# A change to a kernel

A Trainium2 kernel in Tile. Each change is traced through the code before it is run; then its result is given, and at the end why.

## The inputs

From the reference program:

~~~python
D_MODEL = 1024
BATCH = 1
SEQ = 2048
DEPTH = 2
DEC_BATCH = 1
DEC_SEQ = 512
PAST_LEN = 128
HEAD_DIM = 64
N_HEADS = D_MODEL // HEAD_DIM
N_KV_HEADS = N_HEADS // 4
GROUP = N_HEADS // N_KV_HEADS
ATTN_WIDTH = N_HEADS * HEAD_DIM
KV_WIDTH = N_KV_HEADS * HEAD_DIM
ATTN_IN_WIDTH = 2 * ATTN_WIDTH + 2 * KV_WIDTH
WINDOW = 128
BLOCK = 128
NUM_BUCKETS = 32
MAX_DISTANCE = 128
N_FGROUPS = 4
FGROUP_CH = D_MODEL // N_FGROUPS
FOURIER_WIDTH = D_MODEL
RMS_EPS = 1e-6
N_MIXERS = 2
N_ATTN_LAYERS = (DEPTH + 1) // 2
N_FOURIER_LAYERS = DEPTH // 2
kernel_name = "hybrid_window_gqa_fnet_encoder"
_drawn_inputs = setup_inputs
def setup_inputs(seed: int = 0) -> dict:
    key = jax.random.key(seed)
    ks = jax.random.split(key, 12)
    f32 = jnp.float32
    return {
        "x_prompt": jax.random.normal(ks[0], (BATCH, SEQ, D_MODEL), f32),
        "x_sample": jax.random.normal(ks[1], (DEC_BATCH, DEC_SEQ, D_MODEL), f32),
        "rel_bias": 0.5 * jax.random.normal(ks[2], (NUM_BUCKETS, N_HEADS), f32),
        "attn_norm": 1.0 + 0.02 * jax.random.normal(ks[3], (N_ATTN_LAYERS, D_MODEL), f32),
        "attn_w_in": jax.random.normal(ks[4], (N_ATTN_LAYERS, D_MODEL, ATTN_IN_WIDTH), f32) * D_MODEL ** -0.5,
        "attn_w_out": jax.random.normal(ks[5], (N_ATTN_LAYERS, ATTN_WIDTH, D_MODEL), f32) * ATTN_WIDTH ** -0.5,
        "attn_sink": 0.5 * jax.random.normal(ks[6], (N_ATTN_LAYERS, N_HEADS), f32),
        "fourier_norm": 1.0 + 0.02 * jax.random.normal(ks[7], (N_FOURIER_LAYERS, D_MODEL), f32),
        "fourier_w_gate": jax.random.normal(ks[8], (N_FOURIER_LAYERS, D_MODEL, FOURIER_WIDTH), f32) * D_MODEL ** -0.5,
        "fourier_w_out": jax.random.normal(ks[9], (N_FOURIER_LAYERS, FOURIER_WIDTH, D_MODEL), f32) * FOURIER_WIDTH ** -0.5,
        "final_norm": 1.0 + 0.02 * jax.random.normal(ks[10], (D_MODEL,), f32),
    }
def setup_inputs(seed=0):
    import zlib
    import numpy as np
    out = dict(_drawn_inputs(seed))
    spreads = {}
    factors = {'attn_norm': 8.0, 'attn_sink': 8.0, 'fourier_norm': 36.032, 'final_norm': 8.532}
    for name, (base, spread) in spreads.items():
        noise = np.random.default_rng([zlib.crc32(name.encode()), seed]).standard_normal(out[name].shape)
        drawn = base * np.exp(spread * noise) if base else spread * noise
        out[name] = __import__('jax').numpy.asarray(drawn.astype(out[name].dtype))
    for name, factor in factors.items():
        out[name] = (out[name] * factor).astype(out[name].dtype)
    return out
~~~

## The kernel

This version passes the check below. Parts that the changes do not touch are left out, as marked.

~~~python
import math
from collections import namedtuple
from contextlib import ExitStack
import concourse.bass as bass
from concourse import mybir
from concourse.masks import make_identity
from concourse._compat import with_exitstack
F32 = mybir.dt.float32
F32R = mybir.dt.float32r
BF16 = mybir.dt.bfloat16
I32 = mybir.dt.int32
AF = mybir.ActivationFunctionType
ALU = mybir.AluOpType
PSUM = bass.MemoryType.PSUM
ISSUE = mybir.DependencyInfo(mybir.DependencyClass.NoSync, mybir.DependencyReason.DATA)
DRAM = bass.MemoryType.DRAM
P = 128
D = 1024
SEQ = 2048
DEC = 512
T = SEQ + DEC
KD = D // P
# ... lines 23 to 27 left out
LINE = 512
LATE = (8, 9)
AGAIN = (0, 10, 11, 12)
CH = 512
CHUNKS = [(2048, SEQ, T), (0, 0, SEQ), (512, 0, SEQ), (1024, 0, SEQ), (1536, 0, SEQ)]
# ... lines 33 to 37 left out
):
    nc = tc.nc
    PE, ACT, DVE, POOL, SP = nc.tensor, nc.scalar, nc.vector, nc.gpsimd, nc.sync
    cpool = ctx.enter_context(tc.tile_pool(name="cpool", bufs=1))
    main = ctx.enter_context(tc.tile_pool(name="main", bufs=1))
    xp = ctx.enter_context(tc.tile_pool(name="xp", bufs=1))
    wstack = ctx.enter_context(ExitStack())
# ... lines 45 to 51 stand in the diff
    POOL.memset(mhalf, -0.5)
    g0s = cpool.tile([P, KD], F32, name="g0s")
    x1d = dram.tile([T, D], F32, name="x1d")
    s2d = [dram.tile([n, D], F32, name=f"s2d{i}") for i, n in enumerate((SEQ, DEC))]
# ... lines 56 to 64 left out
    def bank(name):
        if turning:
            return two_banks(name)[:, 0]
        return banks[-1].tile([P, 512], F32, tag="bank", name=name)
    turning = []
    def two_banks(name):
        return turning[0].tile([P, 2, 512], F32, tag="two", name=name)
# ... lines 72 to 87 left out
        return main.tile(shape, dtype, align_bytes=LINE, tag="hT", bufs=8, name=name)
    def inv_rms(ss, n, name, place=lambda ins: None):
        inv = main.tile([P, 8], F32, tag="inv", bufs=2, name=name)
# ... lines 91 to 93 left out
    def matmul3(out, a, b, start, stop, more=False, behind=None):
        for i, j in ((0, 0), (0, 1), (1, 0)):
            ins = pe(PE.matmul(out, a[i], b[j], start=start and i + j == 0, stop=stop and i == 1, skip_group_check=more))
            after(ins, behind)
        return ins
    def fetch_w(n, name, late=None):
        w32 = stage[late is not None or n > 19 or n in (6, 7, 18, 19)](f"w32{name}")
        load = SP.dma_start(w32, w_in[n] if n < 20 else w_out[(n - 20) // 4, (n - 20) % 4])
        if late:
            after(load, late)
        last_fetch[0] = load
        return w32
    def load_w(c, n, name, lo_engine=None, late=None, w32=None):
# ... lines 107 to 126 left out
        if late or n not in LATE + AGAIN:
# ... lines 128 to 130 left out
    def after(ins, anchor):
        if anchor is not None:
            tc.add_manual_dep(ins.ins, anchor.ins.name, ISSUE, reason="issue order")
    def seq(engine, ins):
        after(ins, chain.get(engine))
        chain[engine] = ins
        return ins
    def pe(ins):
        return seq(PE, ins) if PE in chain else ins
# ... lines 140 to 146 stand in the diff
                tok, lo_t, hi_t = CHUNKS[c]
                nt = min(640, hi_t - tok) // P
                ss = main.tile([P, 8], F32, tag="ss", bufs=2, name=f"ss{c}")
                xs = []
                def one(i):
# ... lines 152 to 157 left out
                    while len(xs) < min(nt, i + (2 if c > 1 else 1)):
                        t = len(xs)
                        xs.append(xtile([P, D], F32, f"xs{c}_{t}"))
                        after(SP.dma_start(xs[t], x[tok + t * P : tok + (t + 1) * P, :]), last_exp[0] or last_x[0])
# ... lines 162 to 181 stand in the diff
                n = min(640, hi_t - tok)
                hs, halo = [], []
                for k in range(KD):
                    if invb is None:
# ... lines 186 to 204 left out
                    if n > CH:
# ... lines 206 to 210 left out
                        )
# ... lines 212 to 221 stand in the diff
                    turned = PE.transpose(gp, g0r, ident[:KD, :KD])
                    after(turned, warm)
                elif i > WARM // 2:
# ... lines 225 to 251 left out
            def bias_rows():
# ... lines 253 to 259 left out
                ohr = ap.tile([33, 512], F32R, tag="tmp", bufs=2, name="ohr")
# ... lines 261 to 267 stand in the diff
                DVE.tensor_copy(brow, bp[:NH])
                POOL.dma_start(rowd, brow)
                sk = ap.tile([P, NH], F32, tag="sk", name="sk")
# ... lines 271 to 279 stand in the diff
            kall = ap.tile([P, 4, 2, 768], F32R, align_bytes=LINE, name="kwin")
            kwin = [kall[:, g] for g in range(4)]
            vblk = {}
            last_exp, last_evac, last_mul, last_lo = [None], [None], [None], [None]
            def scaled(ps, invb, name):
                if invb is not None:
                    DVE.tensor_tensor(ps, ps, invb[:, :CH], ALU.mult)
                return ps
            def kv_proj(c, hs, halo, norms=None, early=None):
# ... lines 289 to 305 left out
                wk = early or [load_w(c, 8 + t, f"k{c}_{t}", DVE) for t in range(2)]
                def wslice(w, k, c0, n):
                    hi, lo = w[k // 4]
                    ks = slice((k % 4) * 256 + c0, (k % 4) * 256 + c0 + n)
# ... lines 310 to 321 stand in the diff
                    ACT.copy(kh, ps)
                wv = []
                if norms is not None:
                    wv.append(load_w(c, 10, f"v{c}_0", DVE))
                    steps = norms()
# ... lines 327 to 331 left out
                else:
                    for t in range(2):
                        evac_k(t, kps[t], n, own0 + P)
                wv += [load_w(c, 10 + t, f"v{c}_{t}", DVE) for t in range(len(wv), 2)]
                blocks = [(hs, own0 + i * P, (tok + own0) // P + i) for i in range(n // P)]
                if halo:
# ... lines 338 to 351 stand in the diff
                        sc = 0.5
                        if inv is not None:
# ... lines 354 to 356 left out
                        DVE.scalar_tensor_tensor(v[:, :, 1, :], vp, sc, f32(v[:, :, 0, :]), ALU.mult, ALU.subtract)
                        vblk[b] = v
                if norms is not None:
# ... lines 360 to 411 stand in the diff
                st = {}
                def start(behind=None):
                    bt = ap.tile([P, 2, 386], F32, tag="bias", bufs=2, name=f"b{c}_{p}")
                    load = SP.dma_start(
# ... lines 416 to 423 left out
                def sinks():
# ... lines 425 to 429 left out
                    elif not c:
                        after(ends, last_inv[0])
                def span(b):
                    gb = tok // P + b
# ... lines 434 to 459 stand in the diff
                        scale=1.0, scalar=3.0e38, op0=ALU.add, op1=ALU.min, accum_out=s[:, 386:387],
                    ))
                def exps(b, j):
                    e0, e1 = edges(b)
                    s = st[b, j]
                    last_exp[0] = seq(ACT, ACT.activation(
                        s[:, e0:e1], s[:, e0:e1], AF.Exp, bias=s[:, 386:387], scale=-1.0, accum_out=s[:, 387:388]
                    ))
                def divide(b, j, act):
# ... lines 469 to 476 left out
                    else:
                        seq(DVE, DVE.tensor_scalar(s[:, ks], s[:, ks], den, None, ALU.mult, ALU.add, accum_out=s[:, 386:387]))
                def transp(b, second):
                    gb, k0, k1 = span(b)
# ... lines 481 to 490 stand in the diff
                                rows = slice(64 * h, 64 * h + 64)
                                pe(PE.transpose(
                                    ps[h][:, kb, j, :], ss[j][rows, 1 + kb * P : 1 + (kb + 1) * P], ident[rows, rows]
# ... lines 494 to 533 stand in the diff
                        up = seq(ACT, ACT.copy(hi, o))
                        low = eng.tensor_tensor(lo, o, f32(hi), ALU.subtract)
                        if eng is DVE:
# ... lines 537 to 540 left out
                def width(b):
                    gb, k0, k1 = span(b)
                    return k1 - k0
# ... lines 544 to 563 stand in the diff
                    if place is None:
                        place = main.tile([P, 512], F32, tag="xr", bufs=3, name=f"xr{c}_{half}_{i}")
                    load = load_q.dma_start(place, x[tok + i * P : tok + (i + 1) * P, half * 512 : half * 512 + 512])
# ... lines 567 to 571 left out
                    t = ap.tile([P, 6, 512], F32, align_bytes=LINE, tag="pt", bufs=1, name=f"xrl{c}")
# ... lines 573 to 575 left out
                def evac(half):
                    if inner and half == 0:
                        places()
                    for i in range(4):
                        if inner:
# ... lines 581 to 597 stand in the diff
                    cs = slice(i * 256, i * 256 + 256)
                    after(POOL.tensor_tensor(out[:, cs], a[:, cs], b[:, cs], op), last_lo[0])
            def gate_sums(k):
                rows = []
                def load():
                    for r in (2 * k, 2 * k + 1):
                        t = xtile([P, 2, 512], F32, f"w32g{r}")
                        src = w_gate[:, r // 2, :, (r % 2) * 512 : (r % 2) * 512 + 512]
                        after(SP.dma_start(t, src.rearrange("h p c -> p h c")), last_exp[0])
                        rows.append(t)
# ... lines 608 to 625 left out
                def load():
                    for r in (k, k + 4):
                        t = xtile([P, 2, 512], F32, f"w32e{r}")
                        src = w_fout[:, r // 2, :, (r % 2) * 512 : (r % 2) * 512 + 512]
                        after(SP.dma_start(t, src.rearrange("h p c -> p h c")), last_exp[0])
                        rows.append(t)
# ... lines 632 to 639 left out
                def split(dst, row, half):
                    src = rows[row][:, half]
                    t = xtile([P, 2, 512], F32R, f"e{k}_{row}{half}")
                    seq(ACT, ACT.copy(t[:, 0], src))
                    pieces(t[:, 1], src, f32(t[:, 0]), ALU.subtract)
                    stores.append((f32(dst), f32(t)))
# ... lines 646 to 697 left out
            for c in range(len(CHUNKS)):
# ... lines 699 to 704 left out
                if c:
                    invb0 = kv_proj(c, hs, halo)
                else:
                    invb0 = kv_proj(c, hs, halo, first_norms, early)
                rowd, sk = bias
# ... lines 710 to 737 stand in the diff
                        if i == 24:
                            norm_steps = stats(c + 1)
# ... lines 740 to 746 stand in the diff
                        AHEAD[i]()
                    if c == 0 and i % 8 == 3 and 1 <= i // 8 < 3:
                        load_w(0, LATE[i // 8 - 1], f"late{i // 8}", late=last_exp[0])
                for n in range(17):
                    new = (at[n // 2], 2 * (n % 2)) if n < 16 else None
                    old = (at[(n - 1) // 2], 2 * ((n - 1) % 2)) if n else None
                    order = older = ()
                    if new:
                        order = sorted((new[1], new[1] + 1), key=new[0].width)
# ... lines 756 to 824 stand in the diff
                        op[i]()
                        op[i] = lambda: None
                tail = op
            return tail
# ... lines 829 to 835 stand in the diff
                return fp.tile(shape, dtype, align_bytes=LINE, tag="L", bufs=20, name=name)
            def right(shape, dtype, name):
                return zp.tile(shape, dtype, align_bytes=LINE, tag="R", bufs=16, name=name)
# ... lines 839 to 841 left out
            def split(t, src, lo_engine=DVE, place=lambda key, ins: ins):
                place("act", ACT.copy(t[:, 0], src))
                for cs in (slice(0, 256), slice(256, 512)) if lo_engine is POOL else (slice(0, 512),):
                    place("dve", lo_engine.tensor_tensor(t[:, 1, cs], src[:, cs], f32(t[:, 0, cs]), ALU.subtract))
                return t[:, 0], t[:, 1]
# ... lines 847 to 883 left out
                def __init__(self, n, ts):
                    self.n, self.ts, self.x, self.ps, self.A, self.F, self.S = n, ts, [None, None], {}, {}, {}, {}
                    self.zs = [None, None]
                def load(self, i, queue=SP):
                    t = self.ts[i]
                    self.x[i] = xtile([P, D], F32, f"x1_{t}")
                    queue.dma_start(self.x[i], x1d[t * P : (t + 1) * P, :])
# ... lines 891 to 926 left out
                def parts(self, i):
                    self.S[i] = split(left([P, 2, 512], F32R, f"S{i}_{self.n}"), self.F[i])
# ... lines 929 to 989 left out
            def gates(pr, hooks):
# ... lines 991 to 993 left out
                X = psum2.tile([P, 512], F32, tag="acc", name=f"X{n}")
# ... lines 995 to 998 left out
                    th = main.tile([P, 512], F32, tag="xr", bufs=3, name=f"gt{pr.ts[i]}_{half}")
# ... lines 1000 to 1084 left out
            for i, s in enumerate(tail):
# ... lines 1086 to 1090 left out
                if i in (8, 10):
                    pairs[1].norms((8, 10).index(i) ^ 1)
                if 1 <= i < 9:
                    w, k = split_steps[i - 1]
# ... lines 1095 to 1100 stand in the diff
            def turns1(pr):
# ... lines 1102 to 1161 left out
            gfb = fp.tile([P, D], F32, tag="gb", bufs=1, name="gfb")
# ... lines 1163 to 1242 left out
                def scaled():
                    ins = placed("dve", DVE.scalar_tensor_tensor(x2, x2, inv[:, 0:1], gfb, ALU.mult, ALU.mult))
                    after(ins, last_b[0])
                    after(SP.dma_start(out_rows(r), x2), last_read[0])
# ... lines 1247 to 1274 left out
            class Outs:
                def __init__(self, k1, us):
                    self.n, self.us, self.ps, self.A, self.F, self.S, self.x2 = k1, us, {}, {}, {}, {}, None
                def load(self):
                    self.x2 = [residual(r) for u, r in self.us]
# ... lines 1280 to 1320 left out
                def rest(self):
                    self.halve(3)
                    self.own(1, 1)
                def products(self, hooks, last=False):
# ... lines 1325 to 1347 left out
                    X = psum2.tile([P, 512], F32, tag="acc", name=f"Xo{self.n}")
# ... lines 1349 to 1362 left out
                    else:
                        ya, yb = zt("ya"), zt("yb")
                        weighed = DVE.tensor_tensor(ya, xa, gfb, ALU.mult)
# ... lines 1366 to 1398 left out
                    inv = main.tile([P, 8], F32, tag="inv", bufs=2, name="invl")
# ... lines 1400 to 1443 left out
                def get():
                    s2s.extend(gated(name, r, place) for r, place in zip(tiles, s2_places))
# ... lines 1446 to 1508 left out
            A, S = ALU.add, ALU.subtract
# ... lines 1510 to 1521 left out
            turning.append(es.enter_context(tc.tile_pool(name="psum4", bufs=2, space=PSUM, reuse_waits="tile")))
# ... lines 1523 to 1560 left out
                t = main.tile([P, 512], F32, tag="xr", bufs=3, name=name)
# ... lines 1562 to 1635 left out
    half, exact = 16, 8
# ... lines 1637 to 1646 left out
    def parts(a):
        m, e = np.frexp(a)
        hi = np.ldexp(np.round(m * 4096.0) / 4096.0, e)
        return hi.astype(np.float32), (a - hi).astype(np.float32)
# ... lines 1651 to 1657 left out
    for k1 in range(9):
        th = 2.0 * np.pi * ((n2 * (k1 + 16 * k2)) % SEQ) / SEQ
        cs, sn = parts(np.cos(th)), parts(np.sin(th))
# ... lines 1661 to 1706 left out
~~~

## The check

Each version is built for the chip and then run in the instruction-level simulator with its race detector on. The run must end, and the outputs must be finite and agree with the reference within bounds. A version can fail by a data race, a semaphore race, a deadlock, NaN or inf, wrong values, a read of memory that it has not written, or a refusal by the build. The simulator fills memory that was never written with NaN and refuses most reads of bytes that still belong to an earlier tile. Tile gives a tile its slot at its first write; tiles of one tag take their slots in the order in which the code first writes them, while other ready work may be reordered; a deadlock over slots is found when the kernel is built. The race detector takes semaphore waits and drains, with what follows from them, as order. Queue order serves between TensorE's matmuls and transposes, except in the row-tile case below; on another engine it does not order a compute instruction's write after an earlier compute instruction's read, whatever the distance. It also counts as data races, when nothing orders them, two engines on one PSUM bank and 32-partition quadrant, reads included; two matmuls from different row tiles of one tiling mode into one bank and quadrant; and two Pool instructions in which different Q7 cores both read or both write the same 16 partitions, the cores being counted from each operand's start partition. A wait on an engine's compute instruction covers its earlier compute instructions. Most reads of SBUF or PSUM bytes last written under another tensor's name are refused, padding included.

## Change 1, to the kernel above

~~~diff
--- before.py
+++ after.py
@@ -45,7 +45,9 @@
     wp = wstack.enter_context(tc.tile_pool(name="wp", bufs=1, side="right"))
     dram = ctx.enter_context(tc.tile_pool(name="dram", bufs=1, space=DRAM))
     pstack = ctx.enter_context(ExitStack())
-    banks = [pstack.enter_context(tc.tile_pool(name="psum", bufs=4, space=PSUM))]
+    banks = []
+    pj = pstack.enter_context(tc.tile_pool(name="psum", bufs=1, space=PSUM)).tile([P, 4, 512], F32, name="pj")
+    spt = pstack.enter_context(tc.tile_pool(name="spsum", bufs=1, space=PSUM)).tile([P, 4, 512], F32, name="spt")
     ident = cpool.tile([P, P], F32, name="ident")
     make_identity(nc, ident)
     mhalf = cpool.tile([P, 8], F32, name="mhalf")
@@ -140,7 +142,6 @@
     def attention_phase():
         with ExitStack() as es:
             ap = es.enter_context(tc.tile_pool(name="attn", bufs=1))
-            spsum = es.enter_context(tc.tile_pool(name="spsum", bufs=1, space=PSUM))
             stage.append(lambda name: wp.tile([P, D], F32, align_bytes=LINE, tag="uT", bufs=8, name=name))
             stage.append(lambda name: xtile([P, D], F32, name))
             def stats(c):
@@ -162,20 +163,29 @@
                 return [lambda i=i: one(i) for i in range(nt + 1)] + [
                     lambda: inv_rms(ss, nt, f"inv{c}", lambda ins: seq(DVE, ins) if c > 1 else None)
                 ]
-            def spread(c, inv, place=None):
+            def spread_halves(c, inv):
                 tok, lo_t, hi_t = CHUNKS[c]
                 nt = min(640, hi_t - tok) // P
-                if c:
-                    invb = ap.tile([P, 640], F32, tag="invb", name=f"invb{c}")
-                else:
-                    invb = main.tile([P, 512], F32, tag="xr", bufs=3, name=f"invb{c}")
-                step = 3 if place is None else 4
-                for i0 in range(0, nt, step):
-                    m = min(step, nt - i0)
-                    ps = spt[3 - i0 // 3][:, 2:386] if place is None else place
-                    for i in range(m):
-                        PE.transpose(ps[:, i * P : (i + 1) * P], inv[:, i0 + i : i0 + i + 1].to_broadcast([P, P]), ident)
-                    last_inv[0] = ACT.copy(invb[:, i0 * P : (i0 + m) * P], ps[:, : m * P])
+                invb = ap.tile([P, 640], F32, tag="invb", name=f"invb{c}")
+                for i in range(nt):
+                    for h in range(2):
+                        rows = slice(64 * h, 64 * h + 64)
+                        pe(PE.transpose(
+                            spt[:, 2 + h, i * 64 : i * 64 + 64], inv[rows, i : i + 1].to_broadcast([64, P]), ident[rows, rows]
+                        ))
+                by_half = invb.rearrange("p (i h q) -> p h i q", h=2, q=64)
+                for h in range(2):
+                    last_inv[0] = ACT.copy(
+                        by_half[:, h, :nt], spt[:, 2 + h, : nt * 64].rearrange("p (i q) -> p i q", q=64)
+                    )
+                return invb
+            def spread(c, inv, place):
+                tok, lo_t, hi_t = CHUNKS[c]
+                nt = min(640, hi_t - tok) // P
+                invb = main.tile([P, 512], F32, tag="xr", bufs=3, name=f"invb{c}")
+                for i in range(nt):
+                    PE.transpose(place[:, i * P : (i + 1) * P], inv[:, i : i + 1].to_broadcast([P, P]), ident)
+                last_inv[0] = ACT.copy(invb[:, : nt * P], place[:, : nt * P])
                 return invb
             def make_h(c, invb, between={}):
                 tok, lo_t, hi_t = CHUNKS[c]
@@ -212,10 +222,10 @@
                         halo.append((hl[:, k % 4, 0], hl[:, k % 4, 1]))
                 return hs, halo
             idle = nc.const_aps.tensor(1.0, [P, 512], BF16)
-            ps = bank("idle")
+            ps = pj[:, 3]
             g0r = ap.tile([KD, P], F32, tag="tmp", bufs=2, name="g0r")
             ACT.dma_start(g0r, g0.rearrange("(k p) -> k p", p=P))
-            gp = bank("g0t")[:, :KD]
+            gp = pj[:, 2, :KD]
             for i in range(WARM):
                 warm = PE.matmul(ps, idle[:, :P], idle, start=True, stop=True)
                 if i == WARM // 2:
@@ -261,7 +271,7 @@
                 POOL.tensor_copy(ohr, oh)
                 after(ACT.copy(rbs[:, 0], rb), last_h[0])
                 after(DVE.tensor_tensor(rbs[:, 1], rb, f32(rbs[:, 0]), ALU.subtract), last_h[1])
-                bp = bank("bp")
+                bp = pj[:, 0]
                 for part in range(2):
                     PE.matmul(bp[:NH], rbs[:, part], ohr, start=not part, stop=part == 1)
                 brow = ap.tile([NH, 512], F32, tag="tmp", bufs=2, name="brow")
@@ -271,9 +281,6 @@
                 after(SP.dma_start(sk, bass.AP(sink.tensor, sink.offset, [[0, P], [1, NH]])), last_x[0])
                 DVE.tensor_scalar(sk, sk, -1.0, None, ALU.mult)
                 return rowd, sk
-            spt = []
-            for i in range(4):
-                spt.append(spsum.tile([P, 512], F32, name=f"spt{i}"))
             def zeros(s):
                 for cs in (slice(0, 2), slice(386, 388)):
                     DVE.memset(s[:, cs], 0.0)
@@ -310,12 +317,12 @@
                     return hi[:, ks], lo[:, ks]
                 def cols(h, c0, n):
                     return h[0][:, c0 : c0 + n], h[1][:, c0 : c0 + n]
-                kps = [spt[1 + t][:, :n] for t in range(2)]
+                kps = [(pj if c else spt)[:, 1 + t, :n] for t in range(2)]
                 for k in range(KD):
                     for t in range(2):
                         matmul3(kps[t], wslice(wk, k, t * P, P), cols(hs[k], own0, n), k == 0, k == KD - 1)
                 if halo:
-                    ps = spt[3][:, :256]
+                    ps = pj[:, 3, :256]
                     for k in range(KD):
                         matmul3(ps, halo[k], wslice(wk, k, 0, 256), k == 0, k == KD - 1)
                     kh = ap.tile([P, 256], F32, tag="tmp", bufs=2, name=f"kh{c}")
@@ -338,14 +345,15 @@
                     blocks.append((halo, 0, tok // P + 4))
                 for i0 in range(0, len(blocks), 4):
                     group = blocks[i0 : i0 + 4]
-                    ps = [bank(f"vp{c}_{i0}_{i}")[:, :256] for i in range(1 if norms else 0, len(group))]
                     if norms:
-                        ps.insert(0, spt[3][:, :256])
+                        ps = [spt[:, 3, :256]] + [pj[:, i, :256] for i in range(1, 4)]
+                    else:
+                        ps = [spt[:, i, :256] for i in range(4)] if not i0 else [pj[:, 2, :256]]
                     for k in range(KD):
                         for i, (src, c0, b) in enumerate(group):
                             matmul3(ps[i], cols(src[k], c0, P), wslice(wv, k, 0, 256), k == 0, k == KD - 1)
                         if norms is not None and k == 4:
-                            invb = spread(c, inv, spt[0])
+                            invb = spread(c, inv, spt[:, 0])
                     for i, (src, c0, b) in enumerate(group):
                         v = ap.tile([P, 4, 2, HD], F32R, align_bytes=LINE, tag="v", bufs=6, name=f"v{c}_{b}")
                         vp = ps[i].rearrange("p (g d) -> p g d", g=4)
@@ -360,52 +368,62 @@
                     for t in range(2):
                         evac_k(t, kps[t], n, own0 + P)
                 if halo:
-                    pt = spt[0][:, :256]
+                    pt = pj[:, 3, :256]
                     for t in range(2):
                         PE.transpose(pt[:, t * P : t * P + P], kh[:, t * P : t * P + P], ident)
                         evac_k(t, pt[:, t * P : t * P + P], P, CH + P)
-                for t in range(4):
-                    zeros(spt[t])
+                for t in range(2):
+                    zeros(spt[:, t])
                 return invb
-            def qg_proj(c, p, hs, res, invb=None):
-                steps = []
+            class Product:
+                def __init__(self, place, left, right):
+                    self.ps, self.left, self.right, self.done = place, left, right, 0
+                def parts(self, k, rows):
+                    a, b = self.left(k), self.right(k)
+                    return [t[rows] for t in a], [t[rows] for t in b]
+                def flags(self):
+                    self.done += 1
+                    return {"start": self.done == 1, "stop": self.done == 6 * KD, "skip_group_check": True}
+                def whole(self, k):
+                    first = self.done == 0
+                    self.done += 6
+                    matmul3(self.ps, self.left(k), self.right(k), first, self.done == 6 * KD, True)
+            def beside(*pairs):
+                for upper, lower in pairs:
+                    both = []
+                    for h, unit in enumerate((upper, lower)):
+                        if unit is not None:
+                            both.append((unit[0],) + unit[0].parts(unit[1], slice(64 * h, 64 * h + 64)))
+                    for i, j in ((0, 0), (0, 1), (1, 0)):
+                        for out, a, b in both:
+                            pe(PE.matmul(out.ps, a[i], b[j], **out.flags()))
+            def qg_proj(c, i, hs, res, invb=None):
+                p, which = i // 2, "qg"[i % 2]
+                n = 12 + p if i % 2 else p
                 st = {}
                 def fetch():
-                    for which, n in (("q", p), ("g", 12 + p)):
-                        st["w32" + which] = fetch_w(n, f"{which}{c}_{p}")
+                    st["w32"] = fetch_w(n, f"{which}{c}_{p}")
                 def load():
-                    for which, n in (("q", p), ("g", 12 + p)):
-                        st[which] = load_w(c, n, f"{which}{c}_{p}", None if p else DVE, w32=st.get("w32" + which))
-                def mm(which, k):
-                    if k == 0:
-                        st["ps" + which] = bank(f"{which}p{c}_{p}")
+                    st["w"] = load_w(c, n, f"{which}{c}_{p}", None if p else DVE, w32=st.get("w32"))
+                def left(k):
                     ks = slice(k * P, (k + 1) * P)
-                    w = st[which]
-                    matmul3(st["ps" + which], (w[0][:, ks], w[1][:, ks]), hs[k], k == 0, k == KD - 1)
+                    return [t[:, ks] for t in st["w"]]
+                out = Product(pj[:, i % 4], left, lambda k: hs[k])
                 def evac_q():
-                    ps = scaled(st["psq"], invb, f"q{p}")
+                    ps = scaled(out.ps, invb, f"q{p}")
                     qab = ap.tile([P, 2, CH], F32R, align_bytes=LINE, tag="qab", bufs=2, name=f"qab{c}_{p}")
                     seq(ACT, ACT.activation(qab[:, 0], ps, AF.Copy, scale=-0.125))
                     lo = DVE.scalar_tensor_tensor(qab[:, 1], ps, -0.125, f32(qab[:, 0]), ALU.mult, ALU.subtract)
                     seq(DVE, lo)
                     res["q"] = qab
                 def evac_g():
-                    ps = scaled(st["psg"], invb, f"g{p}")
+                    ps = scaled(out.ps, invb, f"g{p}")
                     th = ap.tile([P, CH], F32, tag="tmp", bufs=2, name=f"th{c}_{p}")
                     seq(ACT, ACT.activation(th, ps, AF.Tanh, scale=0.5))
                     s = ap.tile([P, CH], F32, tag="s", bufs=2, name=f"s{c}_{p}")
                     seq(DVE, DVE.scalar_tensor_tensor(s, th, 1.0, ps, ALU.add, ALU.mult))
                     res["s"] = s
-                def one(which, evac, k):
-                    mm(which, k)
-                    if k == KD - 1:
-                        if c == p == 0 and which == "g":
-                            late.append(evac)
-                        else:
-                            evac()
-                for which, evac in (("q", evac_q), ("g", evac_g)):
-                    steps += [lambda which=which, evac=evac, k=k: one(which, evac, k) for k in range(KD)]
-                return fetch, load, steps
+                return fetch, load, out, evac_g if i % 2 else evac_q
             def attention(c, p, res, uTs):
                 tok, lo_t, hi_t = CHUNKS[c]
                 g = p // 2
@@ -434,26 +452,24 @@
                     k0 = 1 if tok + b * P == lo_t else 0
                     k1 = 2 if tok + (b + 1) * P == hi_t else 3
                     return gb, k0, k1
-                def scores(b, banks):
+                def scores(b):
                     gb, k0, k1 = span(b)
                     for i, (qp, kp) in enumerate(((0, 0), (0, 1), (1, 0))):
                         for j in range(2):
                             rows = slice(64 * j, 64 * j + 64)
                             pe(PE.matmul(
-                                banks[j][:, 2 + k0 * P : 2 + k1 * P],
+                                spt[:, j, 2 + k0 * P : 2 + k1 * P],
                                 res["q"][rows, qp, b * P : (b + 1) * P],
                                 kwin[g][rows, kp, b * P + k0 * P : b * P + k1 * P],
                                 start=i == 0,
                                 stop=i == 2,
                             ))
-                    for j in range(2):
-                        st["ps", b, j] = banks[j]
                 def edges(b):
                     gb, k0, k1 = span(b)
                     return (1 + k0 * P, 386) if k1 == 3 else (0, 1 + k1 * P)
                 def biased(b, j):
                     e0, e1 = edges(b)
-                    ps = st.pop(("ps", b, j))
+                    ps = spt[:, j]
                     s = st[b, j] = ap.tile([P, 388], F32, tag="S", bufs=5, name=f"S{c}_{p}_{b}_{j}")
                     seq(DVE, DVE.tensor_tensor_reduce(
                         out=s[:, e0:e1], in0=ps[:, 1 + e0 : 1 + e1], in1=st["bias"][:, j, 386 - e1 : 386 - e0][:, ::-1],
@@ -481,10 +497,7 @@
                     ss = [st.pop((b, j)) for j in range(2)]
                     if not second:
                         st["pts"] = ap.tile([P, 2, 2, 3, 2, P], F32R, align_bytes=LINE, tag="pt", bufs=1, name=f"pts{c}_{p}_{b}")
-                    ps = [bank(f"pt{c}_{p}_{b}_{h}")[:, :384] for h in range(2 - second)]
-                    if second:
-                        ps.append(spt[0][:, 2:386])
-                    ps = st["pt", b] = [t.rearrange("p (k j q) -> p k j q", k=3, j=2) for t in ps]
+                    ps = [spt[:, 2 + h, :384].rearrange("p (k j q) -> p k j q", k=3, j=2) for h in range(2)]
                     for j in range(2):
                         for kb in range(k0, k1):
                             for h in range(2):
@@ -494,40 +507,54 @@
                                 ))
                 def parts(b):
                     gb, k0, k1 = span(b)
-                    for h, ps in enumerate(st.pop(("pt", b))):
+                    for h in range(2):
+                        ps = spt[:, 2 + h, :384].rearrange("p (k j q) -> p k j q", k=3, j=2)
                         hi, lo = (st["pts"][:, i, b % 2, k0:k1, :, 64 * h : 64 * h + 64] for i in range(2))
                         seq(ACT, ACT.copy(hi, ps[:, k0:k1]))
                         seq(DVE, DVE.tensor_tensor(lo, ps[:, k0:k1], f32(hi), ALU.subtract))
-                def av(b):
-                    gb, k0, k1 = span(b)[0], span(b)[1], span(b + 1)[2]
+                def av(b, places):
                     pts = st.pop("pts")
-                    out = st["av"] = bank(f"av{c}_{p}_{b}")
-                    by_b = out.rearrange("p (b c) -> p b c", b=2)
-                    todo = [(gb, slice(1, 4, 2), by_b), (gb + 1, slice(2, 5, 2), by_b)]
-                    if k0 == 0:
-                        todo.append((gb - 1, 0, out[:, :256]))
-                    if k1 == 3:
-                        todo.append((gb + 2, 5, out[:, 256:]))
-                    for n, (kb, at, to) in enumerate(todo):
-                        v = vblk[kb][:, g].rearrange("p a d -> p (a d)")
-                        for part in range(2):
-                            pt = pts[:, part].rearrange("p b k h q -> p (b k) (h q)")[:, at]
-                            pe(PE.matmul(
-                                to, v, pt, start=n == part == 0, stop=part == 1 and n in (1, len(todo) - 1),
-                                skip_group_check=n > 1,
-                            ))
+                    st["av"] = places
+                    products = []
+                    for i in range(2):
+                        gb, k0, k1 = span(b + i)
+                        for kb in range(k0, k1):
+                            v = vblk[gb - 1 + kb][:, g].rearrange("p a d -> p (a d)")
+                            for part in range(2):
+                                pt = pts[:, part, i, kb].rearrange("p h q -> p (h q)")
+                                products.append((i, v, pt))
+                    by_block = [[m for m in products if m[0] == i] for i in range(2)]
+                    def half(swap):
+                        todo = by_block[::-1] if swap else by_block
+                        for n in range(max(map(len, todo))):
+                            for h in range(2):
+                                if n < len(todo[h]):
+                                    i, v, pt = todo[h][n]
+                                    rows = slice(64 * h, 64 * h + 64)
+                                    pe(PE.matmul(
+                                        places[i][:, :256], v[rows], pt[rows], start=not swap and n == 0,
+                                        stop=swap and n == len(todo[h]) - 1, skip_group_check=True,
+                                    ))
+                    return lambda: half(False), lambda: half(True)
                 def out_evac(b):
-                    ps = st.pop("av").rearrange("p (b h q) -> p b h q", b=2, h=2)
+                    places = st.pop("av")
                     t2 = ap.tile([64, 2, 2, P], F32, tag="t2", bufs=1, name=f"t2{c}_{p}_{b}")
-                    last_evac[0] = seq(ACT, ACT.copy(t2, ps[64:128]))
+                    if isinstance(places, list):
+                        groups = [(slice(i, i + 1), t[:, None, :256]) for i, t in enumerate(places)]
+                    else:
+                        groups = [(slice(0, 2), places.whole[:, :, :256])]
+                    groups = [(at, t.rearrange("p b (h q) -> p b h q", h=2)) for at, t in groups]
+                    for at, ps in groups:
+                        last_evac[0] = seq(ACT, ACT.copy(t2[:, at], ps[64:128]))
                     cs = slice(b * P, (b + 2) * P)
                     uT = st["uT"]
                     if p == 7 and b == 2:
-                        o, eng = ps[:, :, 0], DVE
+                        o, eng = groups[0][1][:, :, 0], DVE
                     else:
                         o, eng = ap.tile([P, 2, P], F32, tag="o", bufs=2, name=f"o{c}_{p}_{b}"), POOL
-                    for j in range(2):
-                        seq(DVE, DVE.tensor_tensor(o[64 * j : 64 * j + 64], ps[0:64, :, j], t2[:, :, j], ALU.add))
+                    for at, ps in groups:
+                        for j in range(2):
+                            seq(DVE, DVE.tensor_tensor(o[64 * j : 64 * j + 64, at], ps[0:64, :, j], t2[:, at, j], ALU.add))
                     s, hi, lo = (t.rearrange("p (b q) -> p b q", b=2) for t in (res["s"][:, cs], uT[:, 0, cs], uT[:, 1, cs]))
                     eng.tensor_tensor(o, o, s, ALU.mult)
                     def split():
@@ -544,20 +571,21 @@
                 return start, sinks, width, scores, biased, exps, divide, transp, parts, av, out_evac
             def out_proj(c, uTs):
                 tok = CHUNKS[c][0]
-                steps = []
                 st = {}
-                def mm(half, k, tiles):
-                    if k == 0 and 3 in tiles:
-                        own = [bank(f"op{c}_{half}_{i}") for i in range(3 if half else 1)]
-                        st["ps"] = own + spt[:1] if half else spt[1:] + own
-                    if k % 2 == 0 and 3 in tiles:
-                        st["w", k // 2] = load_w(c, 20 + half * 4 + k // 2, f"o{c}_{half}_{k}")
-                    hi, lo = st["w", k // 2]
-                    ws = slice((k % 2) * 512, (k % 2) * 512 + 512)
+                def load(half, m):
+                    st[half, m] = load_w(c, 20 + half * 4 + m, f"o{c}_{half}_{2 * m}")
+                def product(half, i):
+                    def left(k):
+                        return [t[:, i * P : (i + 1) * P] for t in uTs[k]]
+                    def right(k):
+                        return [t[:, (k % 2) * 512 : (k % 2) * 512 + 512] for t in st[half, k // 2]]
+                    return Product(spt[:, i] if half else pj[:, (3, 2, 1, 0)[i]], left, right)
+                outs = [[product(half, i) for i in range(4)] for half in range(2)]
+                def mm(half, k, tiles=range(4)):
+                    if half and k % 2 == 0:
+                        load(half, k // 2)
                     for i in tiles:
-                        cs = slice(i * P, (i + 1) * P)
-                        a = (uTs[k][0][:, cs], uTs[k][1][:, cs])
-                        matmul3(st["ps"][i], a, (hi[:, ws], lo[:, ws]), k == 0, k == KD - 1)
+                        outs[half][i].whole(k)
                 inner = c < len(CHUNKS) - 1
                 load_q, store_q = SP if inner else POOL, POOL
                 def residual(half, i, place=None):
@@ -581,17 +609,25 @@
                             xt = ahead[half, i]
                         else:
                             xt = residual(half, i, res_tile.pop(0) if res_tile and i == 3 else None)
-                        DVE.tensor_tensor(xt, xt, st["ps"][i], ALU.add)
+                        DVE.tensor_tensor(xt, xt, outs[half][i].ps, ALU.add)
                         store = store_q.dma_start(x1d[tok + i * P : tok + (i + 1) * P, half * 512 : half * 512 + 512], xt)
                         if inner and half:
                             after(store, last_mul[0])
-                steps += [lambda k=k: mm(0, k, (3,)) for k in range(6)]
-                steps += [lambda k=k: mm(0, k, range(3)) for k in range(6)]
-                steps += [lambda k=k: mm(0, k, range(4)) for k in range(6, KD)]
-                steps.append(lambda: evac(0))
-                steps += [lambda k=k: mm(1, k, range(4)) for k in range(KD)]
+                def rest():
+                    for k in (3, 4, 5, 6):
+                        outs[0][0].whole(k)
+                    for i in (1, 2):
+                        outs[0][i].whole(6)
+                    mm(0, 7)
+                steps = [rest, lambda: evac(0)]
+                steps += [lambda k=k: mm(1, k) for k in range(KD)]
                 steps.append(lambda: evac(1))
-                return steps
+                return load, outs[0], steps
+            class Both:
+                def __init__(self, whole):
+                    self.whole = whole
+                def __getitem__(self, i):
+                    return self.whole[:, i]
             Heads = namedtuple("Heads", "start sinks width scores biased exps divide transp parts av out_evac")
             def pieces(out, a, b, op):
                 for i in range(2):
@@ -710,28 +746,38 @@
                 uTs = []
                 res = [{} for p in range(8)]
                 at = [Heads(*attention(c, p, res[p], uTs)) for p in range(8)]
-                fetches, loads, work = [], [], []
-                for p in range(8):
-                    fetch, load, steps = qg_proj(c, p, hs, res[p], invb0)
-                    fetches.append(fetch)
-                    loads.append(load)
-                    work += steps
+                fetches, loads, o, evacs = zip(*(qg_proj(c, i, hs, res[i // 2], invb0) for i in range(16)))
+                load_op, op_tiles, op = out_proj(c, uTs)
+                loads += tuple(lambda m=m: load_op(0, m) for m in range(4))
                 loads[0]()
+                loads[1]()
                 at[0].start()
                 at[0].sinks()
-                ahead_n = 16 if c == 0 else 12
                 chain.pop(PE, None)
-                for s in work[:8]:
-                    s()
-                loads[1]()
-                for s in work[8:ahead_n]:
-                    s()
-                m = 15 * KD - ahead_n
-                quota = [m * (i + 1) // 27 - m * i // 27 for i in range(27)] + [4, 4]
-                assert sum(quota) == len(work) - ahead_n
-                work = work[ahead_n:]
-                op = out_proj(c, uTs)
-                split = None
+                for k in range(KD):
+                    o[0].whole(k)
+                evacs[0]()
+                loads[2]()
+                loads[3]()
+                loads[4]()
+                for k in range(4):
+                    o[1].whole(k)
+                four = range(4)
+                def fills(n):
+                    t0, t1, t2, t3 = op_tiles
+                    if n < 14:
+                        x, y, z = (o + (t3,))[n + 1 : n + 4]
+                        return [((y, k), (x, 4 + k)) for k in four], [((y, 4 + k), (z, k)) for k in four]
+                    if n == 14:
+                        return [((t3, k), (o[15], 4 + k)) for k in four], [
+                            ((t3, 4), (t2, 0)), ((t3, 5), (t2, 1)), ((t2, 0), (t3, 4)), ((t2, 1), (t3, 5)),
+                        ]
+                    if n == 15:
+                        return [((t2, 2 + k), (t1, k)) for k in four], [((t1, k), (t2, 2 + k)) for k in four]
+                    return [((t1, 4), (t0, 0)), ((t1, 5), (t0, 1))], [
+                        ((t0, 0), (t1, 4)), ((t0, 1), (t1, 5)), ((t0, 2), (t3, 6)), ((t3, 6), (t0, 2)),
+                    ]
+                out_evac = None
                 def extra(i):
                     nonlocal norm_steps, invb, inv
                     if c + 1 < len(CHUNKS):
@@ -740,7 +786,7 @@
                         if i >= (38 if c else 24) and i % (2 if c else 4) == 0 and norm_steps:
                             inv = norm_steps.pop(0)()
                         elif i == 56:
-                            invb = spread(c + 1, inv)
+                            invb = spread_halves(c + 1, inv)
                     if c in EXTRA and i in EXTRA[c]:
                         EXTRA[c][i]()
                     if c == len(CHUNKS) - 1 and i in AHEAD:
@@ -756,69 +802,73 @@
                     if old:
                         older = sorted((old[1], old[1] + 1), key=lambda b: 0 if c else old[0].width(b))
                     behind = None
-                    if c == 0 and n in (8, 10):
-                        fetches[n // 2 + 2]()
+                    if c == 0 and n in (6, 8):
+                        for i in (n + 6, n + 7):
+                            fetches[i]()
                         behind = last_fetch[0]
                     if n % 2 == 0 and n < 14:
                         at[n // 2 + 1].start(behind)
-                    if n % 2 and n // 2 + 2 < 8:
-                        loads[n // 2 + 2]()
                     chain.setdefault(PE, None)
+                    first, second = fills(n)
+                    if n == 0:
+                        beside(*(((o[1], 4 + k), (o[2], k)) for k in four))
+                    if old:
+                        old[0].transp(older[0], 0)
                     if new:
                         one, two = order
                         on_act = new[1] if c else one
-                        new[0].scores(one, spt[:2])
-                        if c:
-                            new[0].scores(two, spt[2:])
+                        new[0].scores(one)
+                    split = out_evac() if out_evac else None
+                    if old:
+                        old[0].parts(older[0])
+                    if new:
                         for j in range(2):
                             new[0].biased(one, j)
-                    if old:
-                        old[0].transp(older[0], 0)
-                    if new and not c:
-                        new[0].scores(two, spt[2:])
+                        for j in range(2):
+                            new[0].exps(one, j)
+                    if split:
+                        split()
+                    beside(*first)
+                    if new:
+                        new[0].divide(one, 0, False)
+                        new[0].divide(one, 1, on_act == one)
+                    if n < 15:
+                        evacs[n + 1]()
+                        loads[n + 5]()
                     if old:
                         old[0].transp(older[1], 1)
-                    ahead_j = 2 if n == 15 else 1 if c and old else 0
                     if new:
-                        for j in range(ahead_j):
-                            new[0].biased(two, j)
+                        new[0].scores(two)
                     if old:
-                        for b in older:
-                            old[0].parts(b)
+                        old[0].parts(older[1])
                     if new:
                         for j in range(2):
-                            new[0].exps(one, j)
-                    if split and c:
-                        split()
-                        split = None
-                    if new:
-                        for j in range(ahead_j, 2):
                             new[0].biased(two, j)
-                        while late:
-                            late.pop()()
-                        new[0].divide(one, 0, False)
                         for j in range(2):
                             new[0].exps(two, j)
-                        new[0].divide(one, 1, on_act == one)
                         for j in range(2):
                             new[0].divide(two, j, j and on_act == two)
-                    for i in range(quota[2 * n] if n < 15 else 18 - n):
-                        (work or op).pop(0)()
-                    if split:
-                        split()
-                        split = None
+                    cut = 2 if n == 14 else 3
+                    beside(*second[:cut])
                     if old:
-                        old[0].av(old[1])
-                        split = old[0].out_evac(old[1])
+                        if n > 14:
+                            places = Both(spt[:, 0:2])
+                        elif n % 4 == 3:
+                            places = [pj[:, 3], pj[:, 0]]
+                        else:
+                            places = Both(pj[:, n % 4 : n % 4 + 2])
+                        halves = old[0].av(old[1], places)
+                        halves[0]()
+                    beside(*second[cut : cut + 1])
+                    if old:
+                        halves[1]()
+                        out_evac = lambda old=old: old[0].out_evac(old[1])
+                    beside(*second[cut + 1 :])
                     if n % 2 and n < 15:
                         at[n // 2 + 1].sinks()
                     for i in range(4 * n, 4 * n + 4):
                         extra(i)
-                    if n == 16:
-                        split()
-                    half = quota[2 * n + 1] if n < 14 else 4 if n == 14 else 2
-                    for i in range(half):
-                        (work or op).pop(0)()
+                out_evac()()
                 chain.pop(PE)
                 if c == len(CHUNKS) - 1:
                     for i in range(2):
@@ -829,7 +879,6 @@
     def fourier_phase(tail):
         with ExitStack() as es:
             fp = es.enter_context(tc.tile_pool(name="four", bufs=1, reuse_waits="tile"))
-            psum2 = es.enter_context(tc.tile_pool(name="psum2", bufs=3, space=PSUM, side="right", reuse_waits="tile"))
             gb = fp.tile([P, D], F32, tag="gb", bufs=1, name="g1b")
             mir = fp.tile([P, 8], I32, name="mir")
             def left(shape, dtype, name):
@@ -1095,6 +1144,7 @@
                     take(ready[w, k], k, left, *{"T": ("T2", "T1"), "B": ("B11", "B22")}[w])
             wstack.close()
             pstack.close()
+            psum2 = es.enter_context(tc.tile_pool(name="psum2", bufs=3, space=PSUM, side="right", reuse_waits="tile"))
             p3 = es.enter_context(ExitStack())
             banks.append(p3.enter_context(tc.tile_pool(name="psum3", bufs=5, space=PSUM, reuse_waits="tile")))
             zp = es.enter_context(tc.tile_pool(name="zp", bufs=1, side="right", reuse_waits="tile"))
~~~

### Trace

1. Hunks in order.
- Pools: the 4-slot "bank" pool and four `spt` tiles become two tiles, `pj` and `spt`, each [P,4,512] F32 (4 banks each, 8 in all), both on `pstack`.
- `spsum` leaves the attention stack.
- `spread` splits; `spread_halves` transposes 64-row halves into `spt[:,2+h]`.
- Warm-up uses `pj[:,3]`, `pj[:,2]`; `bp` uses `pj[:,0]`.
- `kv_proj`: fixed banks for K, V and halo; only spt 0 and 1 are zeroed.
- `Product` and `beside`: K=64 half matmuls on rows 0-63 and 64-127; the Q/G product i sits in `pj[:, i%4]`.
- `scores`/`biased` use spt 0,1; `transp`/`parts` use spt 2,3.
- `av` is split into row halves over two `places`; `out_evac` is deferred.
- `out_proj`: tiles t0..t3 in pj 3,2,1,0; half 1 in spt.
- Main loop: new schedule, loads issued earlier.
- `psum2` opens after `pstack.close()`.

2. Space and names. PSUM is 8 of 8 banks in attention, then psum2 3 + psum3 5 = 8. Does anything use `psum2` or `bank` before the new opening? The printed `psum2` uses sit in `gates` and `Outs`; their calls and the lines that run `tail` are left out. No printed attention line calls `bank` any more.

3. Does every product get 48 counts (6·KD)? `whole` adds 6, a half in `beside` adds 3. o[1]: whole k0-3 (24), upper k4-7 at n=0 in the extra `beside`, lower k4-7 in `first`: 48. For n<14, y=o[n+2] gets upper k0-3 in `first` and upper k4-7 in `second`; z=o[n+3] gets lower k0-3; x=o[n+1] gets lower k4-7. t3: lower 0-3 (n=13), upper 0-3, both halves of k4,5 (n=14), both of k6 (n=16), k7 in `rest`. t2: k0,1 (14), k2-5 (15), 6, 7. t1: k0-3 (15), k4,5 (16), 6, 7. t0: k0-2 (16), 3-6, 7. All complete, and `evacs[n+1]` follows the last half of o[n+1].

4. Bank ownership. At trip n, o[n+1] is evacuated from bank (n+1)%4 mid-trip; o[n+2] and o[n+3] are live. `places` are banks n%4 and (n+1)%4, both evacuated: n=1 gives 1,2; n=3 gives 3,0; n=14 gives 2,3. The deferred `out_evac` runs early in trip n+1, before o[n+4] starts in bank n%4 in that trip's `second`. At n=14 the places are banks 2,3 while t2 is `pj[:, (3,2,1,0)[2]]` = bank 1 and t3 = bank 0: disjoint. At n=15 t1 starts in bank 2 in `first`, after `out_evac()` of trip 14's places. For n>14 the places are spt 0,1, written after `biased(two)`. In `av`, each place gets `start` on its first matmul in `half(False)`, and `half(True)` adds the other key rows. Values are consistent.

5. Row tiles on one bank. The Trainium skill, "PSUM — Partial Sum Buffer", states that different row tiles may not access one bank at the same time and that software must synchronise them. The check says queue order does not serve across row tiles. `chain` uses `ISSUE`, a NoSync edge, so it gives issue order only. Order therefore exists only where TensorE has an explicit drain or waits on a semaphore that follows from the earlier matmul.

6. Trip n=0. The extra `beside` writes upper→o[1] (bank 1) and lower→o[2] (bank 2). `first` then swaps: upper→o[2], lower→o[1]. Between them lies `scores(one)`, also K=64 row-tile matmuls, into spt 0,1. Does it wait on something that follows the `beside`? It waits on `qab` from `evacs[0]` and on `zeros`, both traced before the `beside`. No wait there covers those matmuls. So bank 1 is written by row tile 0 and then by row tile 64, with only 64-row matmuls in between and no printed wait. `first`'s operands (weights, `hs`) come from loads traced earlier. No full-row matmul is issued between the two groups.

7. Trip n=0, second half. `first` writes o[2] upper, o[1] lower; `second` writes o[2] upper again, o[3] lower. No swap there. `scores(two)` waits for `biased(one)`, which follows `scores(one)` only.

8. Middle trip, n=5. `second` of trip 4 writes o[7] lower (bank 3); `first` of trip 5 writes o[7] upper. Between them: `transp(older[0])` waits on `divide` and on `parts` of trip 4; `scores(one)` waits on `biased(two)` of trip 4. Those follow `scores(two)` and `transp(older[1])` of trip 4, which were issued before `second`. The deferred `out_evac` waits on `halves[1]`, which covers `second[:4]`, but the next TensorE write gated by it comes in trip 5's `second`. So no printed wait orders this pair either.

9. `av`. `halves[0]` writes place 0 from rows 0-63 and place 1 from rows 64-127; `halves[1]` swaps. Between them is `beside(*second[cut:cut+1])`, three pairs of half matmuls into other banks. At n=1 that pair is ((o[3],7),(o[4],3)). Its inputs were ready earlier, and no instruction of another engine between the halves depends on `halves[0]`. Bank 1 is thus written by both row tiles, output on all 128 partitions, with only distance between them. Distance is not among the orders the check accepts.

10. n=14 to 16. `second` swaps t3/t2 between pairs 1 and 2 with `halves[0]` as spacer. At n=16, `((t0, 2), (t3, 6)), ((t3, 6), (t0, 2))` swap across `halves[1]` (cut=3). The same pattern, again without a semaphore.

11. Can the dependency tracker close these? All the writes go into one tile, `pj`, and overlap as write after write on TensorE. Tile gives two TensorE instructions queue order only within a tensor, so no semaphore is emitted. The design spaces the swaps in time, which orders nothing for the detector.

12. Remaining places. `spread_halves` and `transp` send h=0 to spt 2 and h=1 to spt 3 throughout; `scores` sends j to spt j: one row tile per bank. nt·64 ≤ 320 columns fit. `biased` reads columns 1..386 of spt 0,1; pads come from `zeros`, and the writes at n>14 come after the last `biased`, with re-zeroing in the next `kv_proj`. Halo: `pj[:,3,:256]` is read by `ACT.copy(kh, ps)` and then overwritten by transposes that read `kh`, so ordered. Weight slots: `loads[n+5]` holds about five weights live; `load_w`'s tag and `bufs` are left out, so a slot deadlock cannot be judged. `late` loses its printed users.

13. Weighing. Counts, flags and bank ownership close in steps 3, 4 and 12. The open fault is two row tiles of one tiling mode accumulating into one `pj` bank with no semaphore between, first met at c=0, n=0 (banks 1 and 2), repeated in every `av` and every trip. It does not depend on schedule. A build-time deadlock over weight slots would come earlier but rests on unseen lines. The forecast is a PSUM bank conflict reported as a data race.

Verdict before the run: it fails with a data race (chance of passing: 17 in 100).

### Result

The version failed with a data race.

~~~text
PsumBankConflict: PSUM bank conflict (core 0): PE WRITE(pj_72) and the earlier PE WRITE(pj_72) both use PSUM bank 2, partitions 0-31, and nothing orders them: the earlier instruction is PE instruction #231 and engine PE is only synchronized with PE instructions through #195. PSUM collision: two Tensor Engine matmuls from different row tiles (stationary operands at SBUF partitions 64 and 0, tiling mode 64x128) write the same PSUM bank quadrant (partitions 0-127 and 0-127) without ordering. The PE array runs different row tiles of one tiling mode concurrently; on trn2 this is NRT error 1004 (PSUM_COLLISION) at 4 or more fp32 columns per matmul and silently wrong sums at 1-2 columns.
Prior Instruction I-578 :  PE Matmult out=[dt.float32@pj_72_set+1024:[[2048, 128], [1, 512]]] in=[dt.float32r@h0_3_204_set+65536:[[1024, 64], [1, 512]], dt.float32r@wq0_1_513_set+132480:[[2048, 64], [1, 128]]] start_tensor_calc=False stop_tensor_calc=False tile_size=(64, 128) tile_position=(64, 0) 
Current Instruction I-591 :  PE Matmult out=[dt.float32@pj_72_set+1024:[[2048, 128], [1, 512]]] in=[dt.float32r@h0_0_185_set:[[1024, 64], [1, 512]], dt.float32r@wq0_1_513_set:[[2048, 64], [1, 128]]] start_tensor_calc=False stop_tensor_calc=False tile_size=(64, 128) tile_position=(0, 0) 
~~~

## Why change 1 failed

Another version passed the same check. Against the failing version:

~~~diff
--- before.py
+++ after.py
@@ -13,6 +13,7 @@
 ALU = mybir.AluOpType
 PSUM = bass.MemoryType.PSUM
 ISSUE = mybir.DependencyInfo(mybir.DependencyClass.NoSync, mybir.DependencyReason.DATA)
+DONE = mybir.DependencyInfo(mybir.DependencyClass.Sync, mybir.DependencyReason.DATA)
 DRAM = bass.MemoryType.DRAM
 P = 128
 D = 1024
@@ -377,7 +378,7 @@
                 return invb
             class Product:
                 def __init__(self, place, left, right):
-                    self.ps, self.left, self.right, self.done = place, left, right, 0
+                    self.ps, self.left, self.right, self.done, self.last = place, left, right, 0, [None, None]
                 def parts(self, k, rows):
                     a, b = self.left(k), self.right(k)
                     return [t[rows] for t in a], [t[rows] for t in b]
@@ -389,14 +390,25 @@
                     self.done += 6
                     matmul3(self.ps, self.left(k), self.right(k), first, self.done == 6 * KD, True)
             def beside(*pairs):
+                swapped([(unit[0].last, h) for pair in pairs for h, unit in enumerate(pair) if unit is not None])
                 for upper, lower in pairs:
                     both = []
                     for h, unit in enumerate((upper, lower)):
                         if unit is not None:
-                            both.append((unit[0],) + unit[0].parts(unit[1], slice(64 * h, 64 * h + 64)))
+                            both.append((unit[0], h) + unit[0].parts(unit[1], slice(64 * h, 64 * h + 64)))
                     for i, j in ((0, 0), (0, 1), (1, 0)):
-                        for out, a, b in both:
-                            pe(PE.matmul(out.ps, a[i], b[j], **out.flags()))
+                        for out, h, a, b in both:
+                            out.last[h] = pe(PE.matmul(out.ps, a[i], b[j], **out.flags()))
+            def swapped(places):
+                before = []
+                for last, h in places:
+                    if last[1 - h] is not None:
+                        before.append(last[1 - h])
+                        last[1 - h] = None
+                if before:
+                    wait = pe(PE.nop())
+                    for ins in before:
+                        tc.add_manual_dep(wait.ins, ins.ins.name, DONE, reason="other rows of a bank")
             def qg_proj(c, i, hs, res, invb=None):
                 p, which = i // 2, "qg"[i % 2]
                 n = 12 + p if i % 2 else p
@@ -515,7 +527,7 @@
                 def av(b, places):
                     pts = st.pop("pts")
                     st["av"] = places
-                    products = []
+                    products, last = [], [[None, None], [None, None]]
                     for i in range(2):
                         gb, k0, k1 = span(b + i)
                         for kb in range(k0, k1):
@@ -526,12 +538,14 @@
                     by_block = [[m for m in products if m[0] == i] for i in range(2)]
                     def half(swap):
                         todo = by_block[::-1] if swap else by_block
+                        if swap:
+                            swapped([(last[1], 0), (last[0], 1)])
                         for n in range(max(map(len, todo))):
                             for h in range(2):
                                 if n < len(todo[h]):
                                     i, v, pt = todo[h][n]
                                     rows = slice(64 * h, 64 * h + 64)
-                                    pe(PE.matmul(
+                                    last[i][h] = pe(PE.matmul(
                                         places[i][:, :256], v[rows], pt[rows], start=not swap and n == 0,
                                         stop=swap and n == len(todo[h]) - 1, skip_group_check=True,
                                     ))
~~~

The pair is product `o[2]` (weights `wq0_1`, `pj[:, i % 4]` = bank 2, offset 1024 = 2·512) at c=0, n=0.

I-578 is the last matmul of the extra `beside(*(((o[1], 4 + k), (o[2], k)) for k in four))`. It is the lower half at k=3, with weight offset 132480 = 64·2048 + 1024 + 3·128. I-591 opens `beside(*first)` with the upper half at k=0. Between them only the six matmuls of `scores(one)` are traced on TensorE, and `pe` links them by `ISSUE`, a NoSync edge.

The deciding rule comes from the Trainium skill, "PSUM — Partial Sum Buffer", and the message agrees: different row tiles may not use one bank at once, and software must order them. In the earlier kernel the projections used all 128 rows, and `scores` gave each row tile its own bank.

The repair records `out.last[h]`. `swapped` then issues `PE.nop()` with a `DONE` (Sync) dependency on the other row tile's last matmul, and later matmuls chain behind it. That is a real wait, so it cures the fault. The same call in `half(swap)` puts a wait at the `av` swap, which this run did not reach.

The skill reports error 1004 when such writes overlap. Whether six matmuls of distance still allow an overlap on a chip is not settled (not run).

The trace in hindsight. The forecast was right, by the real cause. Steps 5 and 6 decided it. Step 6 concluded on bank 1, but the upper half is issued first, so bank 2 is met first.

False steps:
- Step 8, "comes in trip 5's `second`": `transp(older[1], 1)` is gated earlier, through `parts(older[0])`, though still after `first`.
- Step 10, "swap across `halves[1]`": with cut=3 the spacer is `halves[0]`.
- Step 11, "All the writes go into one tile, `pj`": for n>14, `av` writes `spt[:, 0:2]`.

Steps 2 and 12 rested on left-out lines, and "about five weights" was a guess. The build found no slot deadlock, and the passing version leaves `psum2` and the loads unchanged. It also guards the swaps of steps 8 to 10.

To carry over. When a change splits a matmul into 64-row halves that accumulate into one PSUM bank, list the row tile of each write per bank and find a semaphore wait or an explicit drain at every switch between row tiles of one tiling mode. Issue order and intervening half-row matmuls do not count as order.
